# A change to a kernel

A Trainium2 kernel in raw Bass. Each change is traced through the code before it is run; then its result is given, and at the end why.

## The inputs

From the reference program:

~~~python
D_MODEL = 1024
BATCH = 1
SEQ = 256
DEPTH = 1
MIX_WIDTH = D_MODEL
RWKV_WIDTH = MIX_WIDTH // 2
POOL_WIDTH = MIX_WIDTH - RWKV_WIDTH
HEAD_SIZE = 64
N_HEADS = RWKV_WIDTH // HEAD_SIZE
D_DECAY_LORA = max(32, int(round(1.8 * RWKV_WIDTH ** 0.5 / 32)) * 32)
D_AAA_LORA = max(32, int(round(1.8 * RWKV_WIDTH ** 0.5 / 32)) * 32)
D_GATE_LORA = max(32, int(round(0.6 * RWKV_WIDTH ** 0.8 / 32)) * 32)
POOL_WINDOWS = (2, 4, 8, 16)
N_POOL_GROUPS = len(POOL_WINDOWS)
POOL_GROUP = POOL_WIDTH // N_POOL_GROUPS
D_FF = 256 * ((8 * D_MODEL // 3 + 255) // 256)
SPLIT_SIZES = (RWKV_WIDTH, RWKV_WIDTH, RWKV_WIDTH, D_DECAY_LORA, D_AAA_LORA, D_GATE_LORA, POOL_WIDTH)
RWKV_COLS = sum(SPLIT_SIZES[:6])
IN_COLS = sum(SPLIT_SIZES)
RMS_EPS = 1e-6
GN_EPS = 64e-5
L2_EPS = 1e-12
MIX_WIDTH_2 = D_MODEL
HEAD_DIM = 64
SWA_Q_HEADS = 8
SWA_KV_HEADS = 2
SWA_GROUP = SWA_Q_HEADS // SWA_KV_HEADS
WINDOW = 128
BLOCK = 128
DIFF_HEADS = 4
DIFF_VDIM = 2 * HEAD_DIM
Q_BLOCK = 128
def setup_inputs(seed=0):
    out = dict(first_inputs(seed))
    for name, value in second_inputs(seed + 1).items():
        if name != "x":
            out[name + "_2"] = value
    return out
def setup_inputs(seed=0):
    import zlib
    import numpy as np
    out = dict(_drawn_inputs(seed))
    spreads = {}
    factors = {'w_lora_up': 5.965,
     'a0': 3.165,
     'ln_b': 2.758,
     'g_mix_2': 3.094,
     'sinks_2': 8.0,
     'g_diff_2': 5.406,
     'g_cross_2': 8.0,
     'g_mem_2': 8.0,
     'g_mlp_2': 9.703,
     'g_final_2': 7.953}
    for name, (base, spread) in spreads.items():
        noise = np.random.default_rng([zlib.crc32(name.encode()), seed]).standard_normal(out[name].shape)
        drawn = base * np.exp(spread * noise) if base else spread * noise
        out[name] = __import__('jax').numpy.asarray(drawn.astype(out[name].dtype))
    for name, factor in factors.items():
        out[name] = (out[name] * factor).astype(out[name].dtype)
    return out
~~~

## The kernel

This version passes the check below. Parts that the changes do not touch are left out, as marked.

~~~python
import math
from contextlib import ExitStack
import numpy as np
import concourse.bass as bass
from concourse import mybir
F32 = mybir.dt.float32
F32R = mybir.dt.float32r
I32 = mybir.dt.int32
ALU = mybir.AluOpType
ACT = mybir.ActivationFunctionType
AX_X = mybir.AxisListType.X
P = 128
# ... lines 13 to 36 left out
LEAD = 4
# ... lines 38 to 42 left out
B_CKV = B_FFN2 + 3 * FC
N_CKV = 2 * KC
B_WIN2 = B_CKV + N_CKV
N_WIN2 = 18
B_WOUT2 = B_WIN2 + N_WIN2
# ... lines 48 to 103 left out
def build(nc, t, out):
    ctx = ExitStack()
    with ctx:
# ... lines 107 to 201 left out
        QKV = ar(0, N_WIN2, T)
# ... lines 203 to 273 left out
        c_low, c_sum, ct_mm, ct_ev = \
            sems("c_low c_sum ct_mm ct_ev")
# ... lines 276 to 306 left out
        VALUE_BANKS = [6 + i % 2 for i in range(N_CKV - 1)] + [6]
# ... lines 308 to 325 left out
        def _(sp):
# ... lines 327 to 379 left out
            for i in range(N_CKV):
                load(B_CKV + i, 0, cols("w_ckv_2", i * P))
            for i, k in enumerate(COLS2):
                load(B_WIN2 + i, 0, cols("w_in_2", k * P))
# ... lines 384 to 406 left out
        def _(pe):
# ... lines 408 to 830 left out
            def attention():
                def turn_value(i):
                    pe.wait_ge(c_sum, i + 1)
                    k = i - KC
                    if k >= 2:
                        pe.wait_ge(ct_ev, k if i == N_CKV - 1 else k - 1)
# ... lines 837 to 840 left out
                for i in range(N_CKV):
                    if i == 2:
                        pe.wait_ge(x_upd, 4 * 3)
                    if i == N_CKV - 1:
                        pe.wait_ge(c_sum, i - 1)
                        norm_t("mix2")
                    elif i >= 4:
                        pe.wait_ge(c_sum, i - 3)
# ... lines 849 to 859 left out
                def scores(p):
# ... lines 861 to 864 left out
                    elif p == 4:
                        pe.wait_ge(q_sum, N_WIN2)
# ... lines 867 to 918 left out
                for i in range(N_WIN2):
                    if i >= 3:
                        pe.wait_ge(q_sum, i - 2)
                    if i == 0:
                        pe.wait_ge(ct_ev, KC - 2)
                        first_units(B_WIN2, PS[U_BANKS[0]], PS[U_BANKS[1]], "mix2", 1, True)
                    elif i == 1:
                        turn_memory(N_CKV - 1)
                    else:
                        if i == 3:
                            pe.wait_ge(ct_ev, KC)
                        a_unit_summed(B_WIN2 + i, PS[U_BANKS[i]])
# ... lines 931 to 956 left out
                turn_value(N_WIN2 - 1, 4, 7)
# ... lines 958 to 965 left out
                    last.then_inc(odt_mm, 1)
                scores(5)
                pe.wait_ge(sc_sum, 8)
                for n in range(NT):
                    pe.wait_ge(yt_ready, N_MIXED + (4 if n else 1))
                    b_half(B_WOUT2, 0, XT[:, OUT2_ROWS[0], :], n, start=True)
                turn(3)
                turn(4)
                output(1)
                turn(5)
                turn(6)
                output(2)
                turn(7)
                turn(8)
                for n in (1, 0):
                    pe.wait_ge(pt_ev, 7 if n else 9)
                    for h in range(8):
                        o = PS[6 + n][:, 64 * h:64 * h + 64]
                        kv = slice(64 * (h // 4), 64 * (h // 4) + 64)
                        if n:
                            j, m = 2 * (h % 2) + h // 4, (h // 2) % 2
                            mm(o, pt(j, m, 0), VT2[:, 0, kv], stop=False)
                            last = mm(o, pt(j, m, 1), VT2[:, 1, kv], start=False)
                        else:
                            last = mm(o, pt(4 + h % 2, h // 2, 0), VT2[:, 0, kv])
                    last.then_inc(pv_mm, 1)
                b_half(B_WOUT2 + 3, 0, XT[:, OUT2_ROWS[3], :], 0)
                pe.wait_ge(os_norm, 3)
                pe.wait_ge(pt_ev, 9)
                for b in range(2):
                    for c in (2 * b, 2 * b + 1):
                        for n in range(NT):
                            last = pe.transpose(PS[4 + b][:, (c % 2) * T + n * P:(c % 2) * T + (n + 1) * P],
                                                OSN[:, n, c * P:(c + 1) * P], ident)
                    last.then_inc(odt_mm, 1)
                b_half(B_WOUT2 + 3, 0, XT[:, OUT2_ROWS[3], :], 1)
                for i in range(4, KC):
                    output(i)
            def cross():
                norm_t("cross")
                def scores(h):
                    pe.wait_ge(c_sum, N_CKV + 2 * h + 2)
                    for n in range(NT):
                        for k in range(2):
                            last = mm(PS[h][:, n * T:(n + 1) * T], CQ[:, 2 * h + k, n * P:(n + 1) * P],
                                      CK[:, 2 * h + k, :], start=(k == 0), stop=(k == 1))
                    last.then_inc(sc_mm, 1)
                def turn(h):
                    pe.wait_ge(cp_ready, h + 1)
                    pe.wait_ge(pt_ev, 9 + h)
                    for kb in range(2):
                        for n in range(NT):
                            last = pe.transpose(PS[7][:, kb * T + n * P:kb * T + (n + 1) * P],
                                                CSC[:, h, n * T + kb * P:n * T + (kb + 1) * P], ident)
                    last.then_inc(pt_mm, 1)
                def heads_out(h):
                    pe.wait_ge(pt_ev, 9 + h + 1)
                    if h == 3:
                        pe.wait_ge(yt_ready, N_MIXED + KC + 2)
                    for d in range(2):
                        for kb in range(2):
                            last = mm(PS[4 + h % 3][:, d * T:(d + 1) * T],
                                      CVT[:, kb, h * 2 * P + d * P:h * 2 * P + (d + 1) * P],
                                      CPT[:, h, kb * T:(kb + 1) * T], start=(kb == 0), stop=(kb == 1))
                    last.then_inc(pv_mm, 1)
                def output(c):
                    pe.wait_ge(yt_ready, N_MIXED + KC + c + 1)
                    if c < KC - 1:
                        b_unit(B_CO + c, 0, XT[:, c, :], start=(c == 0))
                    else:
                        b_last(B_CO + c, XT[:, c, :])
                for i in range(KC):
                    if i >= 3:
                        pe.wait_ge(c_sum, N_CKV + i - 2)
                    if i == 0:
                        first_units(B_CQ, PS[C_BANKS[0]], PS[C_BANKS[1]], "cross", 0)
                        pe.wait_ge(x_upd, 4 * 5)
                    elif i > 1:
                        a_unit(B_CQ + i, 0, PS[C_BANKS[i % 3]])
                    if i in (2, 4, 6):
# ... lines 1046 to 1053 stand in the diff
                turn(3)
                pe.wait_ge(sc_exp, 12 + 4)
                output(0)
                heads_out(3)
                for c in range(1, KC):
                    output(c)
            def mlp():
                def up(j, n, dn=0, dj=0, after=None):
                    if j >= 3:
                        pe.wait_ge(r_ready, j - 2 + dj)
                    a_unit(B_MLP + n, dn, PS[4 + j % 3], after)
                def down(j, n, dn=0, dj=0, **k):
                    pe.wait_ge(r_ready, j + 1 + dj)
                    b_unit(B_MLP + n, dn, H[:, j % 3, :], **k)
                up(0, 0, after="mlp")
                up(1, 1)
                down(0, 2, start=True)
                up(2, 3)
                down(1, 4)
                up(3, 5)
                down(2, 6)
                with pe.Fori(0, 9) as i:
                    for k in range(3):
                        up(4 + k, 7 + 2 * k, i * 6, i * 3)
                        down(3 + k, 8 + 2 * k, i * 6, i * 3)
                up(31, 61)
                down(30, 62)
                pe.wait_ge(r_ready, FC2)
                b_last(B_MLP + 63, H[:, 31 % 3, :])
            pe.wait_ge(warm_set, 2)
            warm_up(4)
            pe.wait_ge(const_in, 16)
            pe.wait_ge(first_in, 16)
            pe.transpose(PS[7][:, 0:KC], FIRST, ident[0:KC, 0:KC]).then_inc(vec_tp, 1)
            warm_up(5)
            pe.wait_ge(vec_ready, 1)
            norm_t("ffn1")
            warm_up(8)
            ffn(B_FFN1, 0)
            pe.wait_ge(vec_ready, 2)
            norm_t("mix")
            pe.wait_ge(x_upd, 4 * 1)
            mix()
            norm_t("ffn2")
            pe.wait_ge(x_upd, 4 * 2)
            ffn(B_FFN2, 1)
            attention()
            cross()
            norm_t("mlp")
            pe.wait_ge(x_upd, 4 * 6)
            mlp()
        @block.scalar
        def _(act):
            def split_hi(n, i=None):
                if RAW <= n < 2 * RAW:
                    act.wait_ge(rawx_full[n - RAW], 16)
                else:
                    c = 16 * (n // RAW + (n < RAW))
                    act.wait_ge(raw_full[n % RAW], c if i is None else i * (16 * RING // RAW) + c)
                if n >= RING:
                    act.wait_ge(unit_used, n - RING + 1 if i is None else i * RING + (n - RING + 1))
                act.activation(whi[:, n % RING, :], raw_of(n), ACT.Copy).then_inc(hi_ready, 1)
            splits = Count()
            def split_to(n):
                while splits.n < min(n, N_UNITS):
                    split_hi(splits.n)
                    splits.next()
            def norm_sums(q, src, upd, tiles=range(NT)):
                if q and 0 in tiles:
                    act.activation(SMALL[:, 346 + q:347 + q], con("eps"), ACT.Sqrt)
                for tt in tiles:
                    if upd:
                        act.wait_ge(x_upd, 4 * (upd - 1) + 2 * tt + 2)
                    if q == 0:
                        act.wait_ge(x_in[tt], 16)
                    if q + tt:
                        act.wait_ge(ss, 2 * q + tt)
                    act.activation(SQJ, src[:, tt, :], ACT.Square, accum_out=SS[:, tt:tt + 1]).then_inc(ss, 1)
                    act.wait_ge(ss, 2 * q + tt + 1)
                    act.activation(MS[:, tt:tt + 1], SS[:, tt:tt + 1], ACT.Sqrt, scale=1.0 / D,
# ... lines 1134 to 1146 left out
            def ffn(b, f):
# ... lines 1148 to 1191 left out
                split_to(b + LEAD)
# ... lines 1193 to 1203 left out
                if f:
                    split_to(B_CKV + LEAD)
                    norm_hi("mem", "g_mem_2")
                    norm_sums(3, MEMX, 0)
            def low(i, n, bank, dst, sem_low, sem_sum, base=0):
                split_to(n + LEAD + 1)
# ... lines 1210 to 1213 left out
            def mix():
# ... lines 1215 to 1237 left out
                for i in range(N_WIN):
                    split_to(min(B_WIN + i + LEAD + 1, B_WOUT + RAW))
# ... lines 1240 to 1343 left out
                pooling(1)
                sixth(1)
                rest_of(0)
                across(1)
                split_to(B_WOUT + RING)
                def outward(c):
                    act.wait_ge(s_y_mm, c + 1)
                    act.activation(YO[:, :, c * P:(c + 1) * P], four(PS[7][:, :]), ACT.Copy).then_inc(s_y_ev, 1)
                def deviation(c):
                    act.wait_ge(var_mm, c + 1)
                    act.activation(GVR[0:8, c, :], PS[6 - 2 * c][0:8, 0:P], ACT.Sqrt, scale=1.0 / 64,
                                   bias=con("eps_group", 8)).then_inc(gn_std, 1)
                def upper(c):
                    act.wait_ge(y_val, c + 1)
                    act.activation(XT[:, 0:4, c * P:(c + 1) * P], YO[:, :, c * P:(c + 1) * P], ACT.Copy).then_inc(y_hi, 1)
                for c in range(NT):
                    if c:
                        rest_of(c)
                    act.wait_ge(s_u_mm, c + 1)
                    act.activation(RU[c][:, 1, :], PS[5][:, :], ACT.Copy).then_inc(s_u_ev, 1)
                    if c:
                        split_to(B_WOUT + RING + 1)
                        deviation(0)
                    outward(c)
                upper(0)
                split_to(B_WOUT + RING + 2)
                deviation(1)
                upper(1)
                for c in range(2, LEAD + 1 + KC - RING - 1):
                    split_to(B_WOUT + RING + c + 1)
            def attention():
                row_scale(RRB_MEM, PS[6], RRB_N["mem"])
                for i in range(N_CKV):
                    if i == N_CKV - 1:
                        split_to(B_CKV + i + LEAD + 1)
                        value(i - 2)
                        act.wait_ge(unit_used, B_CKV + N_CKV)
                        norm_hi("mix2", "g_mix_2")
                    low(i, B_CKV + i, PS[Q_BANKS[i % 4]], CLOW, c_low, c_sum)
                    if i == 1:
                        norm_sums(4, X, 3)
                    if i == 4:
                        norm_sums(5, X, 4)
                    if i == 8:
                        row_scale(RRB_ATT, PS[6], RRB_N["mix2"])
                    if KC <= i - 2 < N_CKV - 3:
                        value(i - 2)
                value(N_CKV - 2)
                def exponents(k):
                    j = ORDER[k]
                    kind, n, maps = JOBS[j]
                    act.wait_ge(sc_max, k + 1)
                    nk = (n + 1) * P
                    for m in range(len(maps)):
                        e = SC[:, j, m * nk:(m + 1) * nk]
                        q = 4 * j + m
                        done = m == len(maps) - 1 and kind == "diff"
                        ins = act.activation(e, e, ACT.Exp, bias=NMX[:, q:q + 1], accum_out=SUM[:, q:q + 1])
                        if done:
                            ins.then_inc(sc_exp, 1)
                    if kind == "swa":
                        q = slice(4 * j, 4 * j + len(maps))
                        act.activation(ESK[:, q], ESK[:, q], ACT.Exp).then_inc(sc_exp, 1)
                def turned(k):
                    act.wait_ge(pt_mm, k + 1)
                    act.activation(PTS[:, GROUPS[k], :], PS[TURN_BANKS[k]][:, :], ACT.Copy).then_inc(pt_ev, 1)
                def value_turned(i, n, bank):
                    at = 0 if COLS2[i] == 5 else COLS2[i] - 13
                    act.wait_ge(vt_mm, n + 1)
                    for tt in range(NT):
                        ins = act.activation(VT2[:, tt, at * P:(at + 1) * P], PS[bank][:, tt * P:(tt + 1) * P], ACT.Copy,
                                             scale=RR[:, tt:tt + 1])
                    ins.then_inc(vt_ev, 1)
                def squares(n):
                    act.wait_ge(pv_mm, 2 - n)
                    for h in range(4):
                        ins = act.activation(ODJ[:, (4 * n + h) * P:(4 * n + h + 1) * P], PS[2 + n][:, h * P:(h + 1) * P],
                                             ACT.Square, accum_out=ODS[:, 4 * n + h:4 * n + h + 1])
                    ins.then_inc(od_ss, 1)
                for i in range(N_WIN2):
# ... lines 1424 to 1430 stand in the diff
                    if i in ROPED:
                        r = ROPED.index(i)
                        act.wait_ge(unit_used, B_WIN2 + i + 1)
                        if r >= 2:
                            act.wait_ge(rope_sin, r - 1)
                        for a, b in ((0, 1), (1, 0), (2, 3), (3, 2)):
                            ins = act.activation(SWP[QUADRANTS[a], r % 2, :], PS[U_BANKS[i]][QUADRANTS[b], 0:T], ACT.Copy)
                        ins.then_inc(q_copy, 1)
                    if i == 1:
                        act.wait_ge(lam_arg, 1)
                        act.activation(LEXP, LDOT, ACT.Exp).then_inc(lam_exp, 1)
                    if i == 13:
                        act.wait_ge(rope_done, 9)
                        act.activation(KSW[TOP, :], QKV[BOTTOM, 4, :], ACT.Copy)
                        act.activation(KSW[BOTTOM, :], QKV[TOP, 4, :], ACT.Copy).then_inc(ksw_ready, 1)
                    if i - 2 in VALUES:
                        value_turned(i - 2, VALUES.index(i - 2), 3)
                    if i in EXP_AT:
                        exponents(EXP_AT[i])
# ... lines 1450 to 1456 stand in the diff
                act.activation(ODS, ODS, ACT.Sqrt, scale=1.0 / P, bias=con("eps_block")).then_inc(od_std, 1)
                value_turned(N_WIN2 - 1, 4, 7)
                act.activation(SMALL[:, 359:360], con("eps"), ACT.Exp)
                for h in range(4):
                    act.wait_ge(odt_mm, h // 2 + 1)
                    ins = act.activation(XT[:, 4 + h, 0:T], PS[2 + h // 2][:, (h % 2) * T:(h % 2 + 1) * T], ACT.Copy,
# ... lines 1463 to 1468 stand in the diff
                turned(4)
                exponents(10)
                exponents(11)
                for k in range(5, 9):
                    turned(k)
                split_to(B_WOUT2 + RING)
                for c in range(4):
                    act.wait_ge(odt_mm, 2 + c // 2 + 1)
                    ins = act.activation(XT[:, c, 0:T], PS[4 + c // 2][:, (c % 2) * T:(c % 2 + 1) * T], ACT.Copy)
                    if c % 2:
                        ins.then_inc(o_hi, 1)
                for c in range(KC - 1):
                    split_to(B_WOUT2 + c + LEAD + 1)
            def value(i):
                k = i - KC
                act.wait_ge(ct_mm, k + 1)
                for tt in range(NT):
                    ins = act.activation(CVT[:, tt, k * P:(k + 1) * P], PS[VALUE_BANKS[i]][:, tt * P:(tt + 1) * P], ACT.Copy,
                                         scale=RMEM[:, tt:tt + 1])
                ins.then_inc(ct_ev, 1)
            def cross():
                def exponents(h):
                    act.wait_ge(sc_max, 12 + h + 1)
                    for n in range(NT):
                        q = 2 * h + n
                        ins = act.activation(CSC[:, h, n * T:(n + 1) * T], PS[h][:, n * T:(n + 1) * T], ACT.Exp,
                                             scale=RQ16[:, n:n + 1], bias=CNM[:, q:q + 1], accum_out=CSUM[:, q:q + 1])
                    ins.then_inc(sc_exp, 1)
                def turned(h):
                    act.wait_ge(pt_mm, 9 + h + 1)
                    act.activation(CPT[:, h, :], PS[7][:, :], ACT.Copy).then_inc(pt_ev, 1)
                def heads_hi(h):
                    act.wait_ge(pv_mm, 4 + h + 1)
                    for d in range(2):
                        ins = act.activation(XT[:, 2 * h + d, 0:T], PS[4 + h % 3][:, d * T:(d + 1) * T], ACT.Copy)
                    ins.then_inc(o_hi, 1)
                norm_hi("cross", "g_cross_2")
                split_to(B_CQ + LEAD)
                for i in range(KC):
                    low(i, B_CQ + i, PS[C_BANKS[i % 3]], CLOW, c_low, c_sum, N_CKV)
                    if i == 1:
                        norm_sums(6, X, 5, [0])
                    if i == 2:
                        norm_sums(6, X, 5, [1])
                    if i in (3, 5, 7):
                        exponents((i - 3) // 2)
                    if i in (5, 7):
                        turned((i - 5) // 2)
                exponents(3)
                turned(2)
                heads_hi(0)
                heads_hi(1)
                turned(3)
                heads_hi(2)
                split_to(B_CO + RING)
                heads_hi(3)
                for c in range(KC - 1):
                    split_to(B_CO + c + LEAD + 1)
            def mlp():
                def chunk(j, i=None):
                    dj, dn = (0, 0) if i is None else (i * 3, i * 6)
                    q = j % 3
                    def next_split(k):
                        n = B_MLP + 2 * j + LEAD + k
                        if n < N_UNITS:
                            split_hi(n, i)
                    act.wait_ge(unit_used, B_MLP + max(0, 2 * j - 1) + 1 + dn)
                    if j >= 3:
                        act.wait_ge(r_sum, j - 2 + dj)
                    act.activation(UL[:, q, :], PS[4 + q][:, T:2 * T], ACT.Copy).then_inc(r_low, 1)
                    act.wait_ge(h_val, 2 * FC + j + 1 + dj)
                    if j >= 3:
                        act.wait_ge(unit_used, B_MLP + 2 * (j - 3) + 2 + 1 + dn)
                    act.activation(H[:, q, 0:T], HS[:, q, :], ACT.Copy).then_inc(r_hi, 1)
                    next_split(0)
                    next_split(1)
                split_to(B_MLP + LEAD)
                chunk(0)
                chunk(1)
                norm_sums(7, X, 6, [0])
                chunk(2)
                norm_sums(7, X, 6, [1])
# ... lines 1551 to 1570 left out
            split_to(B_WIN + LEAD)
# ... lines 1572 to 1575 left out
            split_to(B_FFN2 + LEAD)
# ... lines 1577 to 1583 left out
        def _(dve):
# ... lines 1585 to 1593 left out
            def split_to(n):
                while splits.n < min(n, N_UNITS):
                    split_lo(splits.n)
                    splits.next()
# ... lines 1598 to 1688 left out
            def ffn(b, f):
# ... lines 1690 to 1727 left out
                split_to(b + LEAD)
# ... lines 1729 to 1747 left out
                if f:
                    split_to(B_CKV + LEAD)
                    norm_lo("mem", "g_mem_2")
                update_x(2 * f + 1, b + 66, f + 1)
            def mix():
# ... lines 1753 to 1789 left out
                for i in range(N_WIN):
                    split_to(min(B_WIN + i + LEAD + 1, B_WOUT))
# ... lines 1792 to 1995 left out
            def attention():
                norm_scale(3, nth=RRB_N["mem"], rr=RMEM)
                dve.wait_ge(gain_in, 16)
                for i in range(N_CKV):
                    split_to(B_CKV + i + LEAD + 1)
                    if i == N_CKV - 1:
# ... lines 2002 to 2006 left out
                    dve.tensor_tensor(CK[:, i, :] if k < 0 else CTM[:, i % 2, :], PS[Q_BANKS[i % 4]][:, 0:T],
                        CLOW[:, i % 2, :], add).then_inc(c_sum, 1)
                    if k < 0:
                        if i == 0:
                            dve.wait_ge(rrb_ready, RRB_N["mem"])
                        dve.wait_ge(c_sum, i + 1)
# ... lines 2013 to 2071 left out
                for i in range(N_WIN2):
                    if i < N_WIN2 - 1:
                        split_to(B_WIN2 + i + LEAD + 1)
                    bank, k = PS[U_BANKS[i]], COLS2[i]
                    if i in VALUES:
                        dve.wait_ge(unit_used, B_WIN2 + i + 1)
# ... lines 2078 to 2108 left out
                split_to(B_WIN2 + N_WIN2 + LEAD)
# ... lines 2110 to 2130 left out
                for c in range(KC - 1):
                    split_to(B_WOUT2 + c + LEAD + 1)
                update_x(4, B_WOUT2 + KC)
            def cross():
# ... lines 2135 to 2154 left out
                split_to(B_CQ + LEAD)
                for i in range(KC):
                    split_to(B_CQ + i + LEAD + 1)
# ... lines 2158 to 2165 left out
                    dve.wait_ge(c_low, N_CKV + i + 1)
                    dve.tensor_tensor(CQ[:, i, :], PS[C_BANKS[i % 3]][:, 0:T], CLOW[:, i % 2, :], add).then_inc(c_sum, 1)
# ... lines 2168 to 2176 left out
                for c in range(KC - 1):
                    split_to(B_CO + c + LEAD + 1)
                update_x(5, B_CO + KC)
            def mlp():
                def chunk(j, i=None):
                    dj = 0 if i is None else i * 3
                    q = j % 3
                    def next_split(k):
                        n = B_MLP + 2 * j + LEAD + k
# ... lines 2186 to 2197 left out
                split_to(B_MLP + LEAD)
# ... lines 2199 to 2220 left out
            split_to(B_WIN + LEAD)
            mix()
            norm_lo("ffn2", "ffn2_norm")
            split_to(B_FFN2 + LEAD)
# ... lines 2225 to 2302 left out
~~~

## The check

Each version is built for the chip and then run in the instruction-level simulator with its race detector on. The run must end, and the outputs must be finite and agree with the reference within bounds. A version can fail by a data race, a semaphore race, a deadlock, NaN or inf, wrong values, a read of memory that it has not written, or a refusal by the build. The simulator fills memory that was never written with NaN and refuses most reads of bytes that still belong to an earlier tile. The race detector takes semaphore waits and drains, with what follows from them, as order. Queue order serves between TensorE's matmuls and transposes, except in the row-tile case below; on another engine it does not order a compute instruction's write after an earlier compute instruction's read, whatever the distance. It also counts as data races, when nothing orders them, two engines on one PSUM bank and 32-partition quadrant, reads included; two matmuls from different row tiles of one tiling mode into one bank and quadrant; and two Pool instructions in which different Q7 cores both read or both write the same 16 partitions, the cores being counted from each operand's start partition. A wait on an engine's compute instruction covers its earlier compute instructions. Most reads of SBUF or PSUM bytes last written under another tensor's name are refused, padding included.

## Change 1, to the kernel above

~~~diff
--- before.py
+++ after.py
@@ -1046,8 +1046,9 @@
                         scores(i // 2 - 1)
                     if i in (5, 7):
                         turn((i - 5) // 2)
+                pe.wait_ge(c_sum, N_CKV + 7)
+                heads_out(0)
                 scores(3)
-                heads_out(0)
                 turn(2)
                 heads_out(1)
                 heads_out(2)
@@ -1424,7 +1425,7 @@
                     split_to(B_WIN2 + min(i, N_WIN2 - 2) + LEAD + 1)
                     if i == 0:
                         act.wait_ge(c_sum, N_CKV)
-                    if i == 2:
+                    if i == 1:
                         value(N_CKV - 1)
                     if i == 16:
                         act.activation(SMALL[:, 358:359], con("eps"), ACT.Sqrt)
@@ -1450,7 +1451,6 @@
                     if i in TURN_AT:
                         turned(TURN_AT[i])
                 turned(2)
-                split_to(B_WIN2 + N_WIN2 + LEAD)
                 squares(1)
                 squares(0)
                 act.wait_ge(od_ss, 2)
@@ -1463,6 +1463,7 @@
                         scale=GD8)
                     if h % 2:
                         ins.then_inc(o_hi, 1)
+                split_to(B_WIN2 + N_WIN2 + LEAD)
                 for k in range(6, 10):
                     exponents(k)
                 turned(3)
~~~

### Trace

1. The diff, in order.
   - PE `cross()`: adds `pe.wait_ge(c_sum, N_CKV + 7)` and moves `heads_out(0)` ahead of `scores(3)`. This touches PS[4], PS[3], CVT, CPT, `pt_ev`, `pv_mm` and `sc_mm`.
   - ACT `attention()`: `value(N_CKV - 1)` moves from trip 2 to trip 1. This touches PS[6], CVT block 7, `ct_mm` and `ct_ev`.
   - ACT: `split_to(B_WIN2 + N_WIN2 + LEAD)` leaves its place before `squares(1)` and lands after the four XT copies. This touches whi, raw, `unit_used` and `hi_ready`.

2. Is PS[4] free when `heads_out(0)` starts? The Q units use `C_BANKS[i % 3]`; the tuple is not printed. If its first entry is bank 4, the last user is unit 6. Its DVE reader does `.then_inc(c_sum, 1)` as count N_CKV + 7, and DVE waits `c_low` N_CKV + 7 first, so the ACT reader is covered too. The new wait is exactly that count. The loop's own last wait, at i=7, is only N_CKV + 5, so the added line is needed. Another bank order cannot be excluded from the print, but the chosen number matches bank 4 for residue 0.

3. Does `heads_out(1)` lose cover on its bank? `scores(3)` still precedes it and waits `N_CKV + 2 * 3 + 2` = N_CKV + 8, covering every Q unit.

4. Can `heads_out(0)` stall forever? It waits `pt_ev` 10. ACT's `turned(0)` sits in trip 5 and needs `pt_mm` 10, from PE `turn(0)` in trip 5. ACT `exponents(0)` runs in trip 3. None of these needs `scores(3)`. ACT low(7) needs unit 7, already issued on PE. No cycle arises.

5. Does `heads_hi(0)` now overwrite XT too early? It waits `pv_mm` 5. All eight Q units precede `heads_out(0)` on PE, and matmuls complete in program order by the Trainium skill's TensorE page. `scores(3)` reads CQ and CK, not XT. ACT also reaches `heads_hi(0)` only after `exponents(3)`, which waits `sc_max` 16. The `pv_mm` and `sc_mm` orders within each semaphore are unchanged.

6. `value(15)` at trip 1: k=7, so it waits `ct_mm` 8. PE issues the transpose in its trip 1 after `first_units`. That transpose waits `c_sum` 16 and `ct_ev` 7; the latter comes from `value(N_CKV - 2)` before the ACT loop. Splits already cover `B_CKV + 15 + 5` = B_WIN2 + 4, so units 0 and 1 do not need ACT trip 1. PE reaches the transpose without anything behind the moved wait.

7. Bank 6 and CVT: `VALUE_BANKS[15]` is 6, and the later PE reuse is behind `pe.wait_ge(ct_ev, KC)` at i=3. An earlier eighth increment still follows the read. CVT is filled in columns 896:1024, and its first printed reader is `heads_out` in cross. Any arena neighbour is in left-out lines, though blocks 0 to 6 are already written before this loop.

8. What does the moved split contain? At trip 17 the loop goes to B_WIN2 + 16 + 5 = B_WIN2 + 21. The moved call goes to 18 + 4 = 22. It is one unit, B_WIN2 + 21 = B_WOUT2 + 3.

9. Does PE need that unit before the XT copies? PE's first printed use is `b_half(B_WOUT2 + 3, ...)`, far after `scores(5)` and the turns. ACT reaches the split once `odt_mm` is 2, which PE issues before `scores(5)`. `output(1)` and `output(2)` use earlier units, so PE closes.

10. Does DVE need it? DVE's loop likewise stops at 21, and its own `split_to(B_WIN2 + N_WIN2 + LEAD)` does unit 21. The low part presumably follows `hi_ready`; `split_lo` is left out. If DVE stood there before scaling the differential heads from `od_std`, ACT would wait on `odt_mm`, PE on DVE, and DVE on ACT. Whether that scaling sits in lines 2078–2108 or 2110–2130 is not printed. If it comes before the split, only the DVE work behind the split waits, and ACT's `o_hi` increments ahead of its own split do not need it. The print leaves this open.

11. Slot reuse for the moved split: it still takes the same raw and `unit_used` waits inside `split_hi`, now later, so neither the overwrite of whi nor the `hi_ready` count order weakens.

12. Weighing: the first two moves close on `c_sum` N_CKV + 7 and on `ct_mm` 8. The riskiest point is the delayed `hi_ready` of unit B_WOUT2 + 3 against DVE's matching split, which could give a deadlock, but no printed line completes that cycle. The riskiest new access, PS[4] in `heads_out(0)`, is closed by the added wait. The forecast is a pass, with deadlock as the main alternative.

Verdict before the run: it passes the check (chance of passing: 64 in 100).

### Result

The version passed the check.

## Why change 1 passed

A near version deadlocked:

~~~text
DeadlockException: Deadlock detected!
simulate(): machine quiescent with 28 timeline(s) still parked — deadlock:
  core 0 I-3515: parked on SemWait { wait: SyncWait { sync_type: semaphore, id: 224, ant_name: Some("sc_exp"), wait_mode: sem_ge_imm, wait_value: Some(8), wait_reg: None }, receive_overhead_ns: 12 }
  core 0 I-358: parked on SemWait { wait: SyncWait { sync_type: semaphore, id: 103, ant_name: Some("lo_ready"), wait_mode: sem_ge_imm, wait_value: Some(197), wait_reg: None }, receive_overhead_ns: 0 }
[cut]
~~~

From that version to this one:

~~~diff
--- before.py
+++ after.py
@@ -1464,7 +1464,7 @@
                     if h % 2:
                         ins.then_inc(o_hi, 1)
+                split_to(B_WIN2 + N_WIN2 + LEAD)
                 for k in range(6, 10):
-                    split_to(B_WIN2 + N_WIN2 + LEAD)
-                exponents(k)
+                    exponents(k)
                 turned(3)
                 turned(4)
~~~

The easiest place to break was the relocated `split_to(B_WIN2 + N_WIN2 + LEAD)`, beside the exponent loop. In this version it stands once, ahead of `for k in range(6, 10):`, and `exponents(k)` is the loop body. The calls for k = 6, 7, 8 and 9, which are positions in `ORDER`, each add one to `sc_exp`.

In the near version the split was the body and `exponents(k)` stood after the loop, so it ran once, with k = 9. The repeated split was harmless, since `while splits.n < min(n, N_UNITS)` does nothing the second time. Positions 6 to 8 gave no increment. If `EXP_AT`, which is not printed, covers positions 0 to 5, the count could reach at most 7, and the message shows a wait for `sc_exp` 8. ACT was then likely parked in `turned(4)` on `pt_mm` 5, with `exponents(10)` and `exponents(11)` behind it. The parked `lo_ready` 197 is likely a consequence.

The other moves hold. `heads_out(0)` now follows `pe.wait_ge(c_sum, N_CKV + 7)`, which covers the last user of PS[4] if `C_BANKS[0]` is 4. `value(N_CKV - 1)` still waits `ct_mm` 8, and bank 6 is kept by `pe.wait_ge(ct_ev, KC)`. The deciding rule, that a wait needs its increments to be issued, comes from the code and the message.

On a chip. No chip run of this version is shown, and a pass in the simulator leaves that open.

The trace in hindsight. Steps 8 to 10 carried the riskiest move, and steps 2 and 6 closed the other two. Step 2 is incomplete: besides the trip 7 wait for N_CKV + 5, `scores(2)` in trip 6 waits N_CKV + 6, still one short of 7, so its conclusion stands.

Step 2 rested on the unprinted `C_BANKS`, step 9 on the left-out attention `output`, and step 10 on left-out DVE lines. The pass settles the doubt of step 10: no cycle closes through the DVE split. It also shows no conflict on PS[4]. The trace never looked at how the moved call sits beside the `exponents(k)` loop, the place where the near version hung.

To carry over. When a call is moved next to a loop, check which statements form the loop body and count the semaphore increments it issues against the later waits. When work moves onto a PSUM bank earlier, check that a wait covers the bank's last reader.
